# A change to a kernel

A Trainium2 kernel in raw Bass. Each change is traced through the code before it is run; then its result is given, and at the end why.

## The inputs

From the reference program:

~~~python
D_MODEL = 1024
BATCH = 1
SEQ = 1024
DEPTH = 1
DEC_BATCH = 8
DEC_SEQ = 1
PAST_LEN = 8192
PAGE_SIZE = 128
D_MLSTM = D_MODEL // 2
N_HEADS = 4
DK = D_MLSTM // N_HEADS
DV = DK
CHUNK = 128
D_CONV = D_MODEL - D_MLSTM
CONV_W = 31
D_IN = 4 * D_MLSTM + 2 * N_HEADS + 2 * D_CONV
N_GROUPS = 4
EXP_PER_GROUP = 8
N_EXPERTS = N_GROUPS * EXP_PER_GROUP
TOP_K = 2
D_EXPERT = 256
EPS = 1e-6
kernel_name = "hymba_mlstm_conformer_hiermoe_step"
_drawn_inputs = setup_inputs
def setup_inputs(seed: int = 0) -> dict:
    key = jax.random.key(seed)
    ks = jax.random.split(key, 32)
    f32 = jnp.float32
    def nrm(k, shape, scale):
        return jax.random.normal(k, shape, f32) * scale
    return {
        "x_prompt": nrm(ks[0], (BATCH, SEQ, D_MODEL), 1.0),
        "x_sample": nrm(ks[1], (DEC_BATCH, DEC_SEQ, D_MODEL), 1.0),
        "c_prompt": nrm(ks[2], (BATCH, D_MODEL), 1.0),
        "c_sample": nrm(ks[3], (DEC_BATCH, D_MODEL), 1.0),
        "state_mlstm_C": nrm(ks[4], (DEPTH, DEC_BATCH, N_HEADS, DK, DV), 0.1),
        "state_mlstm_n": nrm(ks[5], (DEPTH, DEC_BATCH, N_HEADS, DK), 0.1),
        "state_mlstm_m": nrm(ks[6], (DEPTH, DEC_BATCH, N_HEADS), 1.0),
        "cache_conv": nrm(ks[7], (DEPTH, DEC_BATCH, CONV_W - 1, D_CONV), 0.5),
        "w_ada": nrm(ks[8], (DEPTH, D_MODEL, 6 * D_MODEL), 0.5 * D_MODEL ** -0.5),
        "b_ada": nrm(ks[9], (DEPTH, 6 * D_MODEL), 0.02),
        "norm1_g": 1.0 + nrm(ks[10], (DEPTH, D_MODEL), 0.05),
        "w_in": nrm(ks[11], (DEPTH, D_MODEL, D_IN), D_MODEL ** -0.5),
        "b_igate": nrm(ks[12], (DEPTH, N_HEADS), 0.1),
        "b_fgate": 3.0 + nrm(ks[13], (DEPTH, N_HEADS), 0.5),
        "mh_norm_g": 1.0 + nrm(ks[14], (DEPTH, N_HEADS, DV), 0.05),
        "w_dw": nrm(ks[15], (DEPTH, CONV_W, 1, D_CONV), CONV_W ** -0.5),
        "b_dw": nrm(ks[16], (DEPTH, D_CONV), 0.02),
        "conv_ln_g": 1.0 + nrm(ks[17], (DEPTH, D_CONV), 0.05),
        "conv_ln_b": nrm(ks[18], (DEPTH, D_CONV), 0.02),
        "w_out": nrm(ks[19], (DEPTH, D_MODEL, D_MODEL), D_MODEL ** -0.5),
        "norm2_g": 1.0 + nrm(ks[20], (DEPTH, D_MODEL), 0.05),
        "w_grp_router": nrm(ks[21], (DEPTH, D_MODEL, N_GROUPS), D_MODEL ** -0.5),
        "b_grp_router": nrm(ks[22], (DEPTH, N_GROUPS), 0.01),
        "w_exp_router": nrm(ks[23], (DEPTH, D_MODEL, N_EXPERTS), D_MODEL ** -0.5),
        "b_exp_router": nrm(ks[24], (DEPTH, N_EXPERTS), 0.01),
        "w_gate": nrm(ks[25], (DEPTH, N_EXPERTS, D_MODEL, D_EXPERT), D_MODEL ** -0.5),
        "w_up": nrm(ks[26], (DEPTH, N_EXPERTS, D_MODEL, D_EXPERT), D_MODEL ** -0.5),
        "w_down": nrm(ks[27], (DEPTH, N_EXPERTS, D_EXPERT, D_MODEL), D_EXPERT ** -0.5),
        "final_g": 1.0 + nrm(ks[28], (D_MODEL,), 0.05),
    }
def setup_inputs(seed=0):
    import zlib
    import numpy as np
    out = dict(_drawn_inputs(seed))
    spreads = {}
    factors = {'mh_norm_g': 5.838,
     'b_dw': 6.632,
     'conv_ln_g': 6.049,
     'conv_ln_b': 8.0,
     'norm2_g': 3.067,
     'b_grp_router': 8.0,
     'b_exp_router': 8.0}
    for name, (base, spread) in spreads.items():
        noise = np.random.default_rng([zlib.crc32(name.encode()), seed]).standard_normal(out[name].shape)
        drawn = base * np.exp(spread * noise) if base else spread * noise
        out[name] = __import__('jax').numpy.asarray(drawn.astype(out[name].dtype))
    for name, factor in factors.items():
        out[name] = (out[name] * factor).astype(out[name].dtype)
    return out
~~~

## The kernel

This version passes the check below. Parts that the changes do not touch are left out, as marked.

~~~python
from contextlib import ExitStack
import concourse.bass as bass
from concourse import mybir
F32 = mybir.dt.float32
F32R = mybir.dt.float32r
BF16 = mybir.dt.bfloat16
I32 = mybir.dt.int32
ALU = mybir.AluOpType
ACT = mybir.ActivationFunctionType
AXX = mybir.AxisListType.X
P = 128
D = 1024
KD = D // P
T = 1024
NC_ = T // P
S = 8
NT = NC_ + 1
# ... lines 18 to 23 left out
PAD = CW - 1
# ... lines 25 to 34 left out
NG, EPG, NE, FE = 4, 8, 32, 256
# ... lines 36 to 38 left out
MT = NE + NOV + 2
# ... lines 40 to 44 left out
NAG = 6 * D // AG
MB = 6 * D // P
STEPS = {
# ... lines 48 to 50 left out
    "DVE": (
        "modr_zero dve_consts lists_zero c9T_ready u_ready rows_in sB_ready conv_sum centred "
        "conv_scaled snew_ready sh_ready ssq_ready feats_ready mlstm_done stage1_over gmax_ready "
# ... lines 54 to 60 stand in the diff
STEP = {name: (engine, n + 1) for engine, names in STEPS.items() for n, name in enumerate(names.split())}
class Chain:
    def __init__(self, eng, sem):
        self.eng, self.sem, self.n, self.base = eng, sem, 0, None
# ... lines 65 to 77 left out
def build(nc, x_prompt, x_sample, c_prompt, c_sample, C0, n0, m0, cache, w_ada, b_ada, norm1_g, w_in,
          b_ig, b_fg, mh_g, w_dw, b_dw, cln_g, cln_b, w_out, norm2_g, w_grp, b_grp, w_er, b_er,
          w_gate, w_up, w_down, final_g,
# ... lines 81 to 84 left out
    x2_dram = nc.dram_tensor("x2_scratch", (NTOK, D), F32, kind="Internal").ap()
    h2_dram = nc.dram_tensor("h2_scratch", (NTOK, D), F32, kind="Internal").ap()
    list_dram = nc.dram_tensor("token_list", (P * MT, 1), I32, kind="Internal").ap()
    ye_dram = nc.dram_tensor("expert_results", (2 * NTOK, D), F32, kind="Internal").ap()
    with ExitStack() as ctx:
        sems = {}
        def sem(name):
            if name not in sems:
                sems[name] = ctx.enter_context(nc.semaphore(name))
            return sems[name]
        def step(name):
            return sem("steps_" + STEP[name][0])
        def after(name):
            return STEP[name][1]
# ... lines 99 to 101 left out
        def mark():
            marks_used[0] += 1
            return marks[0:1, marks_used[0] - 1:marks_used[0]]
        def sb(scope, name, shape, dt=F32):
            return scope.enter_context(nc.sbuf_tensor(name, shape, dt))
# ... lines 107 to 111 left out
        ctx.enter_context(nc.allow_non_contiguous_dma(reason="vectors of 32 and 512 elements, turned"))
        ps = ctx.enter_context(nc.psum_tensor("ps", [P, 8, 512], F32))
        marks = sb(ctx, "marks", [1, 64])
        rowmask = sb(ctx, "rowmask", [P, 1])
        ident = sb(ctx, "ident", [P, P])
        ones = sb(ctx, "ones", [P, P])
        ustrict = sb(ctx, "ustrict", [P, P])
        identb = sb(ctx, "identb", [P, P], BF16)
        causal = sb(ctx, "causal", [P, P], BF16)
        epst = sb(ctx, "epst", [P, 1])
        vT = sb(ctx, "vT", [P, NV])
        wdT = sb(ctx, "wdT", [P, CB, CW])
        modT = sb(ctx, "modT", [P, MB, 9])
        A1 = sb(ctx, "A1", [P, KD, 9])
        A2 = sb(ctx, "A2", [P, KD, 9])
        bi = sb(ctx, "bi", [H, 1])
        bf = sb(ctx, "bf", [H, 1])
        ssq = sb(ctx, "ssq", [P, 2, 2])
        logits = sb(ctx, "logits", [P, NT, NR])
        wts = sb(ctx, "wts", [P, 2, NT])
        slots = sb(ctx, "slots", [P, 2, NT], I32)
        sidx = sb(ctx, "sidx", [P, 2, NT], I32)
        tokid = sb(ctx, "tokid", [P, 2, NT], I32)
        lists = sb(ctx, "lists", [P, MT], I32)
        glists = sb(ctx, "glists", [P, MT], I32)
        gcur = sb(ctx, "gcur", [P, 2, 1], I32)
        scur = sb(ctx, "scur", [P, 2, 1], I32)
        passed = sb(ctx, "passed", [1, 2])
        ovx = sb(ctx, "ovx", [1, NOV + 2], I32)
        nov = sb(ctx, "nov", [1, 1], I32)
# ... lines 142 to 149 left out
        c9 = sb(stA, "c9", [9, D])
        vecs = sb(stA, "vecs", [NV, P])
        wdw = sb(stA, "wdw", [CW, CB * P])
        xt = sb(stA, "xt", [P, 2, D])
        xn = sb(stA, "xn", [P, 2, D])
        taken = D + P + CB * P + 4 * D
# ... lines 156 to 180 left out
        wout = sb(st1, "wout", [P, KD, D])
        wr = sb(st1, "wr", [P, KD, NR])
        rbias = sb(st1, "rbias", [P, NR])
        bcv = sb(st1, "bcv", [P, 3, D])
# ... lines 185 to 207 left out
        stL.close()
        x2 = sb(st1, "x2", [P, 2, D])
# ... lines 210 to 215 stand in the diff
        ehi = sb(st2, "ehi", [P, 2, KD, 2 * FE], F32R)
# ... lines 217 to 222 stand in the diff
        ga_ = sb(stR, "ga_", [P, NT, NG])
        gb_ = sb(stR, "gb_", [P, NT, NG])
# ... lines 225 to 232 left out
        r9 = sb(stR, "r9", [P, 10, NT])
        ovc = sb(stR, "ovc", [1, NOV + 2, NE])
# ... lines 235 to 241 stand in the diff
        hid = sb(st2, "hid", [P, FE])
        thi = sb(st2, "thi", [P, 2, P], F32R)
        tlo = sb(st2, "tlo", [P, 2, P], F32R)
        ysb = sb(st2, "ysb", [P, 2, D])
        st2.close()
# ... lines 247 to 254 stand in the diff
        C0_CONV = 4 * H * DH + 2 * H
        SPLITS = NZ // 4
# ... lines 257 to 266 left out
        def bc(ap, n):
            return ap.broadcast_to([P, H, n])
        def hb(ap):
            return ap.rearrange("p (h b) -> p h b", h=H)
        TAILS, MEAN, YB, BB = 4, 6, 6, (6, 0)
        def c0(b, h):
            return z[:, U0 + b // 2, ((b % 2) * H + h) * DH:((b % 2) * H + h + 1) * DH]
        def bcs(i):
            return z[0:S, U0 + i, 0:D]
        def on_all(h, n):
            return ident[0:n, h:h + 1].broadcast_to([n, P])
        def gate_rows(dve, chain):
            dve.wait_ge(sem("gates_ready"), 2)
            dve.wait_ge(step("softplus_ready"), after("softplus_ready"))
            chain(dve.scalar_tensor_tensor(out=gf[:, :], in0=gf[:, :], scalar=0.0, in1=gt[:, :], op0=ALU.min,
                                           op1=ALU.subtract))
# ... lines 283 to 290 left out
            chain(dve.tensor_tensor(negM[:, :], brow[:, 0:T], mrow[:, 0:T], ALU.subtract))
            chain.last(dve.tensor_tensor(rows_[0:H, :].rearrange("h (c t) -> h c t", c=NC_),
                                         negM[:, :].rearrange("h (c t) -> h c t", c=NC_),
                                         mprev[:, :].rearrange("h (c o) -> h c o", o=1).broadcast_to([H, NC_, P]), ALU.add))
            chain(dve.tensor_tensor(gt[:, 0:T], gi[:, 0:T], brow[:, 0:T], ALU.subtract))
# ... lines 296 to 300 left out
            chain.last(dve.tensor_tensor(srow[:, 1, :], srow[:, 1, :], mrow[:, T:NTOK], ALU.subtract))
            chain.last(dve.tensor_tensor(srow[:, 0, :], gi[:, T:NTOK], mrow[:, T:NTOK], ALU.subtract))
            chain.last(dve.tensor_scalar(srow[:, 2, :], mrow[:, T:NTOK], -1.0, None, ALU.mult))
            chain.wait()
            dve.memset(mark(), 0.0).then_inc(step("rows_in"), 1)
        def act_rest(act, chain):
            def signal(name):
                chain.wait()
                act.activation(mark(), epst[0:1, 0:1], ACT.Copy).then_inc(step(name) if name in STEP else sem(name), 1)
            act.wait_ge(step("tails_ps"), after("tails_ps"))
            act.activation(utail[:, :], ps[0:PAD, TAILS, :], ACT.Copy).then_inc(sem("tails_ready"), 1)
            act.activation(usam[:, :], ps[0:S, TAILS + 1, :], ACT.Copy).then_inc(sem("tails_ready"), 1)
            act.wait_ge(step("centred"), after("centred"))
            act.activation(z[:, U0:U0 + CB, PAD:ZW], z[:, GB0:GB0 + CB, PAD:ZW], ACT.Square).then_inc(step("squares"), 1)
            def conv_rstd():
                act.wait_ge(step("sumsq_ps"), after("sumsq_ps"))
                chain.last(act.activation(crstd[:, 0:T], ps[:, MEAN:MEAN + 2, :].rearrange("p b n -> p (b n)"), ACT.Ln,
                                          bias=epst[:, :], scale=1.0 / (CB * P)))
                chain(act.activation(crstd[:, T:NTOK], ps[:, 5, 0:S], ACT.Ln, bias=epst[:, :], scale=1.0 / (CB * P)))
# ... lines 320 to 327 left out
            def broadcasts(k, out):
                for i in range(3):
                    act.wait_ge(sem("bcv_ps"), 3 * k + i + 1)
                    n = (P, S)[k]
                    act.activation(out(i), ps[0:n, BB[k]:BB[k] + 2, :].rearrange("p b n -> p (b n)"), ACT.Copy)\
                       .then_inc(sem("bcv_ready"), 1)
            def sample_stage(c):
                if c == 0:
                    act.wait_ge(step("vtok_ps"), after("vtok_ps"))
                    act.activation(vtok[:, :], ps[0:S, 1, :], ACT.Copy).then_inc(step("vtok_ready"), 1)
                if c == 2:
                    act.wait_ge(step("nnew_ps"), after("nnew_ps"))
                    act.activation(ntok[:, :], ps[0:S * H, 1, 128:128 + DH], ACT.Copy).then_inc(step("nnew_ready"), 1)
                if c in (2, 3):
                    act.wait_ge(step("qc_ps"), after("qc_ps"))
                    for b in range(4 * c - 8, 4 * c - 4):
                        for h in range(H):
                            act.activation(c0(b, h), c0(b, h), ACT.Copy, scale=sB[:, h, 1, b:b + 1])\
                               .then_inc(sem("c0_scaled"), 1)
                if c == 3:
                    act.wait_ge(step("svar_ps"), after("svar_ps"))
                    chain(act.activation(sm[:, 8, :], ps[:, 0, 384:416], ACT.Ln, bias=epst[:, :], scale=1.0 / DH))
                    act.activation(sm[:, 8, :], sm[:, 8, :], ACT.Exp, scale=-0.5).then_inc(step("srstd_ready"), 1)
# ... lines 351 to 353 left out
            def tile_stats(i, n):
# ... lines 355 to 357 left out
                chain(act.activation(ssq[0:n, b, 1:2], ssq[0:n, b, 0:1], ACT.Ln, bias=epst[0:n, :], scale=1.0 / D))
                act.activation(ssq[0:n, b, 1:2], ssq[0:n, b, 1:2], ACT.Exp, scale=-0.5).then_inc(sem("rs2_ready"), 1)
            def tile_h2T(i, n):
# ... lines 361 to 363 left out
                act.activation(h2T[:, :, 0:n],
                               ps[:, 6:8, :].rearrange("p a (k n) -> p (a k) n", k=4)[:, :, 0:n], ACT.Copy)\
                   .then_inc(sem("h2T_ready"), 1)
            for c in range(NC_):
# ... lines 368 to 376 left out
                act.activation(vaug[:, :, 0:DH], ps[:, 3, :].rearrange("p (h d) -> p h d", h=H), ACT.Copy)\
# ... lines 378 to 381 left out
                for h in range(H):
                    act.activation(n2s[:, h, :], ps[:, h // 2, (h % 2) * VA:(h % 2) * VA + VA], ACT.Copy,
# ... lines 384 to 391 left out
                chain(act.activation(lst[:, 2, :], bag[:, :, 1], ACT.Ln, bias=epst[:, :]))
# ... lines 393 to 405 left out
        def dve_rest(dve, chain):
            def signal(name):
                chain.wait()
                dve.memset(mark(), 0.0).then_inc(step(name) if name in STEP else sem(name), 1)
# ... lines 410 to 432 left out
            for k in range(3):
                a, b = (PAD + 512 * k, PAD + 512 * (k + 1)) if k < 2 else (SC, ZW)
                src = ps[:, MEAN + k, :] if k < 2 else ps[:, 5, 0:S]
# ... lines 436 to 453 left out
            def sample_stage(c):
# ... lines 455 to 489 left out
                if c == 4:
                    dve.wait_ge(step("srstd_ready"), after("srstd_ready"))
# ... lines 492 to 587 left out
            dve.memset(mark(), 0.0).then_inc(step("mlstm_done"), 1)
# ... lines 589 to 595 left out
        def pe_rest(pe):
# ... lines 597 to 619 left out
            def broadcasts(k):
                for i, (src, at) in enumerate(((modT, 2 * KD), (A2, 0), (modT, 3 * KD))):
                    if i:
                        pe.wait_ge(sem("bcv_ready"), 3 * k + i)
                    for q in range(KD):
                        if k == 0:
                            out = ps[:, BB[0] + q // 4, (q % 4) * P:(q % 4 + 1) * P]
                            lhs = src[:, at + q, 0:1].broadcast_to([P, P])
                        else:
                            out, lhs = ps[0:S, BB[1] + q // 4, (q % 4) * P:(q % 4 + 1) * P], src[:, at + q, 1:9]
                        mm = pe.matmul(out, lhs, ident[:, :], start=True, stop=True)
                    mm.then_inc(sem("bcv_ps"), 1)
            def sample_stage(c):
                pe.wait_ge(sem("n2_ready"), 4 * (c + 1))
                if c == 0:
                    pe.wait_ge(sem("n0_in"), 16)
                    pe.transpose(ps[:, 0, 0:S * H], ntok[:, :], ident[0:S * H, 0:S * H]).then_inc(step("n0T_ps"), 1)
                    for h in range(H):
                        mm = pe.transpose(ps[0:S, 1, h * DH:(h + 1) * DH], z[:, V0 + h, SC:ZW], ident[:, :])
# ... lines 639 to 647 left out
                if c == 2:
                    pe.transpose(ps[0:S * H, 1, 128:128 + DH], sm[:, 11, :], ident[:, :]).then_inc(step("nnew_ps"), 1)
# ... lines 650 to 652 left out
                if c in (3, 4, 5, 6):
                    for b in (2 * c - 6, 2 * c - 5):
                        if c == 3:
                            pe.wait_ge(step("srstd_ready"), after("srstd_ready"))
# ... lines 657 to 664 left out
            def out_proj(i, n):
# ... lines 666 to 674 left out
                for k in range(KD):
                    if k >= H:
                        lhs = z[:, GB0 + k - H, PAD + i * P:PAD + i * P + n]
                    else:
                        lhs = featT[:, i % 2, k, :] if i < NC_ else featS[:, k, :]
                    for a in range(2):
                        mm = pe.matmul(ps[0:n, bank + a, :], lhs, wout[:, k, a * 512:(a + 1) * 512],
                                       start=(k == 0), stop=(k == KD - 1))
                mm.then_inc(sem("y_ps"), 1)
            def h2_transpose(i, n):
                pe.wait_ge(sem("h2_ready"), i + 1)
                for k in range(KD):
                    mm = pe.transpose(ps[:, 6 + k // 4, (k % 4) * P:(k % 4) * P + n], h2[0:n, k * P:(k + 1) * P],
                                      ident[0:n, 0:n])
# ... lines 689 to 701 left out
            for c in range(NC_):
# ... lines 703 to 711 left out
                pe.matmul(ps[:, 1, :], identb[:, :], causal[:, :].rearrange("p (o n) -> p o n", o=1).broadcast_to([P, H, P]),
# ... lines 713 to 717 left out
                for h in range(H):
                    mm = pe.transpose(ps[:, 3, h * P:(h + 1) * P], z[:, V0 + h, tok], ident[:, :])
                mm.then_inc(sem("v_ps"), 1)
                for h in range(H):
                    mm = pe.transpose(ps[:, 2, h * P:(h + 1) * P], z[:, K0 + h, tok], ident[:, :])
# ... lines 723 to 759 left out
                for h in range(H):
                    mm = pe.transpose(ps[:, 4, h * P:(h + 1) * P], hn[:, h, :], ident[:, :])
# ... lines 762 to 767 left out
            router(NC_ - 1, P)
            h2_transpose(NC_, S)
# ... lines 770 to 794 stand in the diff
                e = sp.value_load(ovx[0:1, bass.ds(j, 1)], min_val=0, max_val=NE - 1)
                weights(sp, e, b, free)
# ... lines 797 to 799 left out
            with sp.Fori(PAIRS, PAIRS + NOV // 2) as r:
                with sp.If(np_ + PAIRS > r):
# ... lines 802 to 808 stand in the diff
                if t >= 2:
                    sp.wait_ge(sem(f"y_out{b}"), 16 * (t // 2))
                sp.dma_start(xf[0:m, b, :], x2_dram[t * P:t * P + m, :]).then_inc(sem(f"xf_in{b}"), 16)
# ... lines 812 to 819 stand in the diff
            for s, v in (("out_done", 16 * 4), ("m_out", 32), ("c_out", 64), ("state_out", 32), ("x2_out1", 16 * 4),
                         ("h2_out", 16 * NT), ("y_out0", 16 * 5), ("y_out1", 16 * 4)):
# ... lines 822 to 825 left out
        def moe_pool(pool, chain):
            pool.wait_ge(step("lists_zero"), after("lists_zero"))
# ... lines 828 to 833 stand in the diff
                for c in range(2):
# ... lines 835 to 840 stand in the diff
                pool.tensor_copy(gcur[:, b, :], glists[:, bass.ds(e, 1)]).then_inc(sem("gcur_ready"), 1)
                pool.wait_ge(sem("gcur_ready"), e * 2 + 1)
                pool.tensor_tensor(passed[0:1, 0:1], ones[0:1, 0:1], ones[0:1, 0:1], ALU.add).then_inc(sem("gcur_ready"), 1)
                pool.wait_ge(sem("h2_out"), 16 * NT)
                pool.indirect_dma_start(out=xg[:, b, :], out_offset=None, in_=h2_dram,
                                        in_offset=bass.IndirectOffsetOnAxis(ap=gcur[:, b, :], axis=0),
                                        bounds_check=NTOK - 1, oob_is_err=False).then_inc(sem(f"xg_in{b}"), 16)
            def scatter(e, b, free):
                if free is not None:
                    pool.wait_ge(sem(f"ye_out{b}"), free)
                pool.tensor_copy(scur[:, b, :], lists[:, bass.ds(e, 1)]).then_inc(sem("scur_ready"), 1)
# ... lines 852 to 854 left out
                pool.indirect_dma_start(out=ye_dram, in_=ysb[:, b, :], in_offset=None,
                                        out_offset=bass.IndirectOffsetOnAxis(ap=scur[:, b, :], axis=0),
                                        bounds_check=2 * NTOK - 1, oob_is_err=False).then_inc(sem(f"ye_out{b}"), 16)
            def dlo_part(e, b):
# ... lines 859 to 872 stand in the diff
                dlo_part(2 + b, b)
                gather(4 + b, b, 3 + b)
                scatter(1 + b, 1 - b, 16 if b else None)
            def expert(e, b, free):
                dlo_part(e, b)
                gather(e + 2, b, e + 1)
                scatter(e - 1, 1 - b, free)
            with pool.Fori(2, PAIRS) as r:
# ... lines 881 to 884 left out
            with pool.Fori(PAIRS, PAIRS + NOV // 2) as r:
                with pool.If(np_ + PAIRS > r):
                    for b in range(2):
                        expert(r * 2 + b, b, r * 16 + (16 * b - 16))
            scatter(np_ * 2 + (NE - 1), 1, np_ * 16 + 16 * (PAIRS - 1))
        def moe_act(act, chain):
            act.wait_ge(step("gmax_ready"), after("gmax_ready"))
            act.activation(gb_[:, :, :], gb_[:, :, :], ACT.Exp).then_inc(step("gexp_ready"), 1)
            act.wait_ge(step("ediff_ready"), after("ediff_ready"))
            act.activation(r9[:, 5, :], r9[:, 5, :], ACT.Exp).then_inc(step("eexp_ready"), 1)
            def e_hi(e, b, landed, free):
                act.wait_ge(sem(f"w_in{b}"), landed)
                if free is not None:
                    act.wait_ge(sem("gu_ps"), free)
                act.activation(ehi[:, b, :, :], eraw[:, b, :, :], ACT.Copy).then_inc(sem("ehi_ready"), 1)
            def d_hi(e, b, free):
                if free is not None:
                    act.wait_ge(sem("down_ps"), free)
                act.activation(dhi[:, b, :, :], draw[:, b, :, :], ACT.Copy).then_inc(sem("ehi_ready"), 1)
            def x_hi(e, b):
                act.wait_ge(sem("xgT_ps"), e + 1)
                act.activation(xhi[:, b, :, :], ps[:, 0:2, :].rearrange("p a (k n) -> p (a k) n", k=4), ACT.Copy)\
                   .then_inc(sem("xhi_ready"), 1)
            def silu(e):
                act.wait_ge(sem("gu_ps"), e + 1)
                act.activation(gs[:, :], ps[:, 2, 0:FE], ACT.Silu).then_inc(sem("gs_ready"), 1)
            def t_hi(e):
                act.wait_ge(sem("hidT_ps"), e + 1)
                act.activation(thi[:, :, :], ps[:, 3, 0:2 * P].rearrange("p (j n) -> p j n", j=2), ACT.Copy)\
                   .then_inc(sem("thi_ready"), 1)
            def y_copy(e, b, free):
                act.wait_ge(sem("down_ps"), e + 1)
# ... lines 917 to 923 stand in the diff
            x_hi(0, 0)
            silu(0)
            x_hi(1, 1)
            t_hi(0)
            def expert(e, b, landed, free):
# ... lines 929 to 931 left out
                y_copy(e - 1, 1 - b, free)
# ... lines 933 to 936 left out
            with act.Fori(2, PAIRS) as r:
# ... lines 938 to 941 left out
            with act.Fori(PAIRS, PAIRS + NOV // 2) as r:
                with act.If(np_ + PAIRS > r):
                    for b in range(2):
                        expert(r * 2 + b, b, r * 48 + (48 + 48 * b), r * 16 - 16 + 16 * b)
# ... lines 946 to 958 stand in the diff
                if t >= 2:
                    act.wait_ge(sem(f"y_out{b}"), 16 * (t // 2))
                chain(act.activation(of[0:m, b, :], xf[0:m, b, :], ACT.Square, accum_out=ssq[0:m, b, 0:1]))
                chain(act.activation(ssq[0:m, b, 1:2], ssq[0:m, b, 0:1], ACT.Ln, bias=epst[0:m, :], scale=1.0 / D))
                act.activation(ssq[0:m, b, 1:2], ssq[0:m, b, 1:2], ACT.Exp, scale=-0.5).then_inc(sem("rf_ready"), 1)
        def moe_dve(dve, chain):
            def signal(name):
                chain.wait()
                dve.memset(mark(), 0.0).then_inc(step(name) if name in STEP else sem(name), 1)
            def by9(ap, n):
# ... lines 969 to 974 stand in the diff
            dve.wait_ge(step("iota_ready"), after("iota_ready"))
            chain(dve.tensor_copy(iot[:, :], ioti[:, :]))
# ... lines 977 to 985 left out
            chain(dve.tensor_tensor(gb_[:, :, :], lg, by9(r9[:, 0, :], NG), ALU.subtract))
            signal("gmax_ready")
            chain(dve.tensor_scalar(ga_[:, :, :], ga_[:, :, :], BIG, -BIG, ALU.mult, ALU.add))
            for g in range(NG):
                chain.last(dve.tensor_tensor(ex[:, :, g * EPG:(g + 1) * EPG], le[:, :, g * EPG:(g + 1) * EPG],
                                             ga_[:, :, g:g + 1].broadcast_to([P, NT, EPG]), ALU.add))
# ... lines 992 to 996 left out
            chain(dve.tensor_tensor(r9[:, 5, :], r9[:, 2, :], r9[:, 1, :], ALU.subtract))
            signal("ediff_ready")
            dve.wait_ge(step("gexp_ready"), after("gexp_ready"))
            chain(dve.tensor_reduce(r9[:, 3, :], gb_[:, :, :], AXX, ALU.add))
            dve.wait_ge(step("eexp_ready"), after("eexp_ready"))
# ... lines 1002 to 1022 left out
            chain(dve.tensor_tensor(ov[:, 2, :], ov[:, 1, :], ov[:, 0, :], ALU.subtract))
            chain(dve.tensor_tensor(ov[:, 2, :], ov[:, 2, :], iot[:, :], ALU.subtract))
# ... lines 1025 to 1034 left out
            chain.last(dve.tensor_scalar(sidx[:, :, :], slots[:, :, :], P - 1, None, ALU.bitwise_and))
            chain(dve.tensor_scalar(sloti[:, :, :], slots[:, :, :], 7, None, ALU.logical_shift_right))
# ... lines 1037 to 1042 stand in the diff
            chain(dve.tensor_reduce(ovf[:, :], ovc[:, :, :], AXX, ALU.add))
            chain(dve.tensor_scalar(ovf[:, :], ovf[:, :], float(NE - 1), None, ALU.min))
            chain.last(dve.tensor_copy(ovx[:, :], ovf[:, :]))
            chain(dve.tensor_copy(nov[:, :], ov[0:1, 1, NE - 1:NE]))
# ... lines 1047 to 1060 stand in the diff
                                  xhi[:, b, :, :].bitcast(F32), ALU.subtract).then_inc(sem("xlo_ready"), 1)
            def hidden(e):
                dve.wait_ge(sem("gs_ready"), e + 1)
                dve.tensor_tensor(hid[:, :].rearrange("t (j p) -> t p j", j=2), gs[:, :].rearrange("t (p j) -> t p j", j=2),
                                  ps[:, 2, FE:2 * FE].rearrange("t (p j) -> t p j", j=2), ALU.mult).then_inc(sem("hid_ready"), 1)
            def t_lo(e):
                dve.wait_ge(sem("thi_ready"), e + 1)
                dve.tensor_tensor(tlo[:, :, :], ps[:, 3, 0:2 * P].rearrange("p (j n) -> p j n", j=2),
                                  thi[:, :, :].bitcast(F32), ALU.subtract).then_inc(sem("tlo_ready"), 1)
            def y_copy(e, b, free):
                dve.wait_ge(sem("down_ps"), e + 1)
# ... lines 1072 to 1079 stand in the diff
            t_lo(0)
            def expert(e, b, free):
                split_lo(e + 1, 1 - b)
                hidden(e)
                x_lo(e + 1, 1 - b)
                y_copy(e - 1, 1 - b, free)
# ... lines 1086 to 1088 left out
            with dve.Fori(2, PAIRS) as r:
# ... lines 1090 to 1092 left out
            with dve.Fori(PAIRS, PAIRS + NOV // 2) as r:
                with dve.If(np_ + PAIRS > r):
                    for b in range(2):
                        expert(r * 2 + b, b, r * 16 - 16 + 16 * b)
            y_copy(np_ * 2 + (NE - 1), 1, np_ * 16 + 16 * (PAIRS - 1))
            for b in range(2):
# ... lines 1099 to 1105 stand in the diff
                dve.wait_ge(sem(f"y12_in{b}"), 16 * (t // 2 + 1))
                ya, yb = y12[0:m, b, 0, :], y12[0:m, b, 1, :]
                chain(dve.tensor_scalar(ya, ya, wts[0:m, 0, t:t + 1], None, ALU.mult))
                chain(dve.scalar_tensor_tensor(out=ya, in0=yb, scalar=wts[0:m, 1, t:t + 1], in1=ya, op0=ALU.mult, op1=ALU.add))
                chain(dve.tensor_tensor(ya, ya, g2b[0:m, t // NC_, :], ALU.mult))
# ... lines 1111 to 1113 left out
                dve.scalar_tensor_tensor(out=of[0:m, b, :], in0=xf[0:m, b, :], scalar=ssq[0:m, b, 1:2], in1=fgb[0:m, :],
                                         op0=ALU.mult, op1=ALU.mult).then_inc(sem("of_ready"), 1)
        def moe_pe(pe):
# ... lines 1117 to 1120 left out
            def x_transpose(e, b, landed):
                pe.wait_ge(sem(f"xg_in{b}"), landed)
                pe.wait_ge(sem("xlo_ready"), e)
                for k in range(KD):
                    mm = pe.transpose(ps[:, k // 4, (k % 4) * P:(k % 4 + 1) * P], xg[:, b, k * P:(k + 1) * P], ident[:, :])
                mm.then_inc(sem("xgT_ps"), 1)
            def gate_up(e, b):
                pe.wait_ge(sem("xlo_ready"), e + 1)
                pe.wait_ge(sem("ehi_ready"), e * 2 + 1)
                pe.wait_ge(sem("elo_ready"), e + 1)
                pe.wait_ge(sem("hid_ready"), e)
                for i, (x, w) in enumerate(((xhi, ehi), (xlo, ehi), (xhi, elo))):
# ... lines 1133 to 1136 left out
            def hid_transpose(e):
                pe.wait_ge(sem("hid_ready"), e + 1)
                pe.wait_ge(sem("tlo_ready"), e)
                for j in range(2):
                    mm = pe.transpose(ps[:, 3, j * P:(j + 1) * P], hid[:, j * P:(j + 1) * P], ident[:, :])
                mm.then_inc(sem("hidT_ps"), 1)
            def down(e, b, free):
                pe.wait_ge(sem("tlo_ready"), e + 1)
                pe.wait_ge(sem("dlo_ready"), e + 1)
                if free is not None:
                    pe.wait_ge(sem("y_sb"), free)
                for a in range(2):
                    for i, (x, w) in enumerate(((thi, dhi), (tlo, dhi), (thi, dlo))):
                        for j in range(2):
# ... lines 1151 to 1157 stand in the diff
            hid_transpose(0)
            def expert(e, b, landed, free):
                gate_up(e, b)
                x_transpose(e + 1, 1 - b, landed)
                down(e - 1, 1 - b, free)
# ... lines 1163 to 1165 left out
            with pe.Fori(2, PAIRS) as r:
# ... lines 1167 to 1170 left out
            with pe.Fori(PAIRS, PAIRS + NOV // 2) as r:
                with pe.If(np_ + PAIRS > r):
# ... lines 1173 to 1186 stand in the diff
            def load(dst, src, s):
                sp.dma_start(dst, src).then_inc(sem(s), 16)
# ... lines 1189 to 1214 left out
            def w_in_load(m, u, col):
                sp.wait_ge(sem("z_done"), m * 4 + 2 * u)
                sp.dma_start(wraw[:, u, :, :], w_in_v[:, :, bass.ds(m * 512 + (col + 256 * u), 256)])\
# ... lines 1218 to 1231 left out
            with sp.Fori(CROUNDS + 2, SPLITS) as m:
# ... lines 1233 to 1239 left out
            load(rbias[:, 0:NG], b_grp.rearrange("(o n) -> o n", o=1).broadcast_to([P, NG]), "wr_in")
            load(rbias[:, NG:NR], b_er.rearrange("(o n) -> o n", o=1).broadcast_to([P, NE]), "wr_in")
# ... lines 1242 to 1273 left out
        def _(pool):
            chain = Chain(pool, sem("pool_chain"))
            pool.memset(ident[:, :], 0.0).then_inc(sem("pool_chain"), 1)
# ... lines 1277 to 1281 left out
            for m in (ident, identb):
# ... lines 1283 to 1289 left out
            def lo(j, u, v):
                pool.wait_ge(sem("whi_ready"), j + 1)
                block = slice(v * P, (v + 1) * P)
                pool.tensor_tensor(wlo[:, u, :, block], wraw[:, u, :, block], whi[:, v, :, :].bitcast(F32), ALU.subtract)\
                    .then_inc(sem("wlo_ready"), 1)
            lo(0, 0, 0)
            for k in range(1, KD, 2):
                pool.wait_ge(sem("hhi_done"), k + 1)
                pool.tensor_tensor(hlo[:, k, :], hf[:, k, :], hhi[:, k, :].bitcast(F32), ALU.subtract)\
                    .then_inc(sem("hlo_odd"), 1)
            def lo_rounds(first, end):
                with pool.Fori(first, end) as m:
# ... lines 1302 to 1307 left out
            pool.memset(mark(), 0.0).then_inc(step("gate_zeroed"), 1)
            lo_rounds(GROUND - 1, GROUND)
            pool.wait_ge(sem("ghi_ready"), 2)
            for i in range(2):
                pool.tensor_tensor(glo[:, :, 32 * i:32 * i + H], wgt[:, :, i * H:(i + 1) * H],
                                   ghi[:, :, 32 * i:32 * i + H].bitcast(F32), ALU.subtract)\
# ... lines 1314 to 1319 left out
        def _(act):
# ... lines 1321 to 1325 left out
            for t in range(NT):
# ... lines 1327 to 1331 left out
                chain(act.activation(ssq[0:n, b, 1:2], ssq[0:n, b, 0:1], ACT.Ln, bias=epst[0:n, :], scale=1.0 / D))
                act.activation(ssq[0:n, b, 1:2], ssq[0:n, b, 1:2], ACT.Exp, scale=-0.5).then_inc(sem("rstd_ready"), 1)
            def mod_rows(g):
# ... lines 1335 to 1339 left out
                for j in range(4):
                    act.activation(modr[32 * j:32 * j + 9, :], ps[32 * j:32 * j + 9, ACC[g], :], ACT.Copy)\
# ... lines 1342 to 1347 left out
            def evac(j, v):
                act.wait_ge(sem("z_done"), j + 3)
                act.activation(z[:, bass.ds(j, 1), PAD:ZW].rearrange("p o (c n) -> p (o c) n", c=3),
                               ps[:, 3 * v:3 * v + 3, 0:TW], ACT.Copy).then_inc(sem("z_evac"), 1)
# ... lines 1352 to 1357 left out
            for _ in range(2):
                act.activation(mark(), epst[0:1, 0:1], ACT.Copy).then_inc(sem("z_evac"), 1)
            hi(0, 0, 0, 16)
            mod_rows(0)
            for k in range(KD):
                act.wait_ge(sem("hf_ready"), k + 1)
                act.activation(hhi[:, k, :], hf[:, k, :], ACT.Copy).then_inc(sem("hhi_done"), 1)
# ... lines 1365 to 1383 left out
            act.activation(mark(), epst[0:1, 0:1], ACT.Copy).then_inc(sem("gates_ready"), 1)
# ... lines 1385 to 1394 left out
            act.activation(mark(), epst[0:1, 0:1], ACT.Copy).then_inc(step("srow_ready"), 1)
# ... lines 1396 to 1409 left out
        def _(dve):
            chain = Chain(dve, sem("dve_chain"))
            dve.memset(modr[:, :], 0.0).then_inc(step("modr_zero"), 1)
            dve.memset(epst[:, :], EPS).then_inc(step("dve_consts"), 1)
            dve.memset(lists[:, :], NOTOK).then_inc(step("lists_zero"), 1)
# ... lines 1415 to 1460 left out
            for k in range(KD):
                hp = hf[:, k, 0:T]
                dve.tensor_scalar(hp, hp, A1[:, k, 0:1], modT[:, k, 0:1], ALU.mult, ALU.add).then_inc(sem("hf_ready"), 1)
# ... lines 1464 to 1470 left out
            dve.memset(mark(), 0.0).then_inc(step("u_ready"), 1)
# ... lines 1472 to 1607 left out
~~~

## The check

Each version is built for the chip and then run in the instruction-level simulator with its race detector on. The run must end, and the outputs must be finite and agree with the reference within bounds. A version can fail by a data race, a semaphore race, a deadlock, NaN or inf, wrong values, a read of memory that it has not written, or a refusal by the build. The simulator fills memory that was never written with NaN and refuses most reads of bytes that still belong to an earlier tile.

## Change 1, to the kernel above

~~~diff
--- before.py
+++ after.py
@@ -54,7 +54,7 @@
         "ediff_ready mask_ready sidx_ready nov_ready glists_ready experts_go experts_done"),
     "ACT": (
         "csilu softplus_ready srow_ready squares crstd_ready vtok_ready conv_done nnew_ready "
-        "srstd_ready gexp_ready eexp_ready g2b_ready"),
+        "srstd_ready gexp_ready eexp_ready"),
     "POOL": (
         "gate_zeroed iota_ready"),
 }
@@ -210,6 +210,8 @@
         h2 = sb(st1, "h2", [P, D])
         h2T = sb(st1, "h2T", [P, KD, P])
         st1.close()
+        g2b = sb(ctx, "g2b", [P, 2, D])
+        fgb = sb(ctx, "fgb", [P, D])
         st2 = ExitStack()
         eraw = sb(st2, "eraw", [P, 2, KD, 2 * FE])
         draw = sb(st2, "draw", [P, 2, 2, D])
@@ -217,6 +219,7 @@
         elo = sb(st2, "elo", [P, 2, KD, 2 * FE], F32R)
         dhi = sb(st2, "dhi", [P, 2, 2, D], F32R)
         dlo = sb(st2, "dlo", [P, 2, 2, D], F32R)
+        xg = sb(st2, "xg", [P, 2, D])
         stR = ExitStack()
         iot = sb(stR, "iot", [P, NE])
         ioti = sb(stR, "ioti", [P, NE], I32)
@@ -235,7 +238,6 @@
         ovf = sb(stR, "ovf", [1, NOV + 2])
         sloti = sb(stR, "sloti", [P, 2, NT], I32)
         stR.close()
-        xg = sb(st2, "xg", [P, 2, D])
         xhi = sb(st2, "xhi", [P, 2, KD, P], F32R)
         xlo = sb(st2, "xlo", [P, 2, KD, P], F32R)
         gs = sb(st2, "gs", [P, FE])
@@ -247,8 +249,6 @@
         st3 = ExitStack()
         y12 = sb(st3, "y12", [P, 2, 2, D])
         xf = sb(st3, "xf", [P, 2, D])
-        g2b = sb(st3, "g2b", [P, 2, D])
-        fgb = sb(st3, "fgb", [P, D])
         of = sb(st3, "of", [P, 2, D])
         st3.close()
         w_in_v = w_in.rearrange("(k p) n -> p k n", p=P)
@@ -770,25 +770,30 @@
             router(NC_, S)
             moe_pe(pe)
         PAIRS = NE // 2
-        def weights(sp, e, b, free):
-            def part(dst, w):
-                src = w[bass.ds(e, 1), :, :].rearrange("o (p k) f -> p (o k) f", p=P)
-                sp.dma_start(dst, src).then_inc(sem(f"w_in{b}"), 16)
+        def gate_up_load(sp, e, b, free):
             if free is not None:
                 sp.wait_ge(sem("elo_ready"), free)
-            part(eraw[:, b, :, 0:FE], w_gate)
-            part(eraw[:, b, :, FE:2 * FE], w_up)
+            for i, w in enumerate((w_gate, w_up)):
+                sp.dma_start(eraw[:, b, :, i * FE:(i + 1) * FE],
+                             w[bass.ds(e, 1), :, :].rearrange("o (p k) f -> p (o k) f", p=P)).then_inc(sem(f"w_in{b}"), 16)
+        def down_load(sp, e, b, free):
             if free is not None:
                 sp.wait_ge(sem("dlo_ready"), free)
-            part(draw[:, b, :, :], w_down)
+            sp.dma_start(draw[:, b, :, :], w_down[bass.ds(e, 1), :, :].rearrange("o (p k) f -> p (o k) f", p=P))\
+              .then_inc(sem(f"w_in{b}"), 16)
+        def weights(sp, e, b, free):
+            gate_up_load(sp, e, b, free)
+            down_load(sp, e, b, free)
         def moe_loads(sp):
             sp.wait_ge(sem("h2_ready"), NT)
             for e in range(2):
                 weights(sp, e, e, None)
-            sp.wait_ge(step("sidx_ready"), after("sidx_ready"))
-            sp.wait_ge(sem("list_done"), 16 * 2 * NT)
-            sp.dma_start(lists[:, :], list_dram.rearrange("(p m) o -> p (m o)", p=P)).then_inc(sem("lists_in"), 16)
-            with sp.Fori(1, PAIRS) as r:
+            sp.dma_start(fgb[:, :], final_g.rearrange("(o n) -> o n", o=1).broadcast_to([P, D])).then_inc(sem("fg_in"), 16)
+            for e in (2, 3):
+                gate_up_load(sp, e, e - 2, e - 1)
+            for e in (2, 3):
+                down_load(sp, e, e - 2, e - 1)
+            with sp.Fori(2, PAIRS) as r:
                 for b in range(2):
                     weights(sp, r * 2 + b, b, r * 2 - 1 + b)
             def further(j, b, free):
@@ -802,7 +807,6 @@
                     for b in range(2):
                         further(r * 2 + (b + 1 - NE), 1 - b, r * 2 + b)
             sp.wait_ge(step("experts_done"), after("experts_done"))
-            sp.dma_start(fgb[:, :], final_g.rearrange("(o n) -> o n", o=1).broadcast_to([P, D])).then_inc(sem("fg_in"), 16)
             sp.wait_ge(sem("x2_out0"), 16 * 5)
             for t in range(NT):
                 b, m = t % 2, rows[t]
@@ -812,8 +816,6 @@
                 sp.dma_start(y12[0:m, b, :, :].rearrange("p c n -> p (c n)"),
                              ye_dram[2 * t * P:2 * (t * P + m), :].rearrange("(t c) n -> t (c n)", c=2))\
                   .then_inc(sem(f"y12_in{b}"), 16)
-                if t == 0:
-                    sp.wait_ge(step("g2b_ready"), after("g2b_ready"))
                 if t >= 1:
                     y_out(sp, t - 1)
             y_out(sp, NT - 1)
@@ -828,6 +830,7 @@
             pool.dma_start(list_dram.rearrange("(p m) o -> p (m o)", p=P), lists[:, :]).then_inc(sem("list_init"), 16)
             pool.wait_ge(step("stage1_over"), after("stage1_over"))
             pool.iota(ioti[:, :], pattern=[[1, NE]], base=0, channel_multiplier=0).then_inc(step("iota_ready"), 1)
+            pool.memset(xg[:, :, :], 0.0).then_inc(sem("xg_zero"), 1)
             pool.wait_ge(sem("list_init"), 16)
             pool.wait_ge(step("sidx_ready"), after("sidx_ready"))
             for t in range(NT):
@@ -835,6 +838,8 @@
                     pool.indirect_dma_start(
                         out=list_dram, out_offset=bass.IndirectOffsetOnAxis(ap=sidx[0:rows[t], c, t:t + 1], axis=0),
                         in_=tokid[0:rows[t], c, t:t + 1], in_offset=None).then_inc(sem("list_done"), 16)
+            pool.wait_ge(sem("list_done"), 16 * 2 * NT)
+            pool.dma_start(lists[:, :], list_dram.rearrange("(p m) o -> p (m o)", p=P)).then_inc(sem("lists_in"), 16)
             def gather(e, b, free):
                 if free is not None:
                     pool.wait_ge(sem("xgT_ps"), free)
@@ -859,14 +864,13 @@
                 pool.wait_ge(sem("ehi_ready"), e * 2 + 2)
                 pool.tensor_tensor(dlo[:, b, :, :], draw[:, b, :, :], dhi[:, b, :, :].bitcast(F32), ALU.subtract)\
                     .then_inc(sem("dlo_ready"), 1)
-            pool.memset(xg[:, :, :], 0.0).then_inc(sem("xg_zero"), 1)
+            dlo_part(0, 0)
             pool.wait_ge(sem("xg_zero"), 1)
             pool.wait_ge(step("glists_ready"), after("glists_ready"))
             for b in range(2):
                 gather(b, b, None)
-            dlo_part(0, 0)
+            dlo_part(1, 1)
             gather(2, 0, 1)
-            dlo_part(1, 1)
             gather(3, 1, 2)
             scatter(0, 0, None)
             for b in range(2):
@@ -917,7 +921,11 @@
                 if free is not None:
                     act.wait_ge(sem(f"ye_out{b}"), free)
                 act.activation(ysb[:, b, 0:512], ps[:, 4 + 2 * b, :], ACT.Copy).then_inc(sem("y_sb"), 1)
-            act.wait_ge(step("experts_go"), after("experts_go"))
+            for k in range(2):
+                act.wait_ge(sem("g2b_ps"), k + 1)
+                m = (S, P)[k]
+                act.activation(g2b[0:m, 1 - k, :], ps[0:m, 4 + 2 * k:6 + 2 * k, :].rearrange("p b n -> p (b n)"), ACT.Copy)\
+                   .then_inc(sem("g2b_ready"), 1)
             for b in range(2):
                 e_hi(b, b, 48, None)
                 d_hi(b, b, None)
@@ -946,13 +954,6 @@
             y_copy(np_ * 2 + (NE - 1), 1, np_ * 16 + 16 * (PAIRS - 1))
             act.wait_ge(step("experts_done"), after("experts_done"))
             act.preload_act_table_set(LNEXP)
-            for k in range(2):
-                act.wait_ge(sem("g2b_ps"), k + 1)
-                m = (S, P)[k]
-                act.activation(g2b[0:m, 1 - k, :], ps[0:m, 4 + 2 * k:6 + 2 * k, :].rearrange("p b n -> p (b n)"), ACT.Copy)\
-                   .then_inc(sem("g2b_copied"), 1)
-            act.wait_ge(sem("g2b_copied"), 2)
-            act.activation(mark(), epst[0:1, 0:1], ACT.Copy).then_inc(step("g2b_ready"), 1)
             for t in range(NT):
                 b, m = t % 2, rows[t]
                 act.wait_ge(sem("xsum_ready"), t + 1)
@@ -969,6 +970,10 @@
                 return ap.rearrange("p (t o) -> p t o", o=1).broadcast_to([P, NT, n])
             def cols(ap, n):
                 return ap.rearrange("p (o n) -> p o n", o=1).broadcast_to([P, NT, n])
+            def split_lo(e, b):
+                dve.wait_ge(sem("ehi_ready"), e * 2 + 1)
+                dve.tensor_tensor(elo[:, b, :, :], eraw[:, b, :, :], ehi[:, b, :, :].bitcast(F32), ALU.subtract)\
+                   .then_inc(sem("elo_ready"), 1)
             for s, v in (("state_out", 32), ("x2_out0", 16 * 5), ("x2_out1", 16 * 4), ("h2_out", 16 * NT)):
                 dve.wait_ge(sem(s), v)
             signal("stage1_over")
@@ -1037,6 +1042,8 @@
             chain(dve.tensor_scalar(sidx[:, :, :], sidx[:, :, :], MT, None, ALU.mult))
             chain(dve.tensor_tensor(sidx[:, :, :], sidx[:, :, :], sloti[:, :, :], ALU.add))
             signal("sidx_ready")
+            for b in range(2):
+                split_lo(b, b)
             for j in range(NOV + 2):
                 chain.last(dve.tensor_scalar(ovc[:, j, :], ov[0:1, 1, :], float(j), None, ALU.is_le))
             chain.wait()
@@ -1047,14 +1054,9 @@
             chain(dve.tensor_scalar(nov[:, :], nov[:, :], 1, None, ALU.add))
             chain(dve.tensor_scalar(nov[:, :], nov[:, :], 1, None, ALU.logical_shift_right))
             signal("nov_ready")
-            dve.wait_ge(sem("list_done"), 16 * 2 * NT)
             dve.wait_ge(sem("lists_in"), 16)
             dve.tensor_scalar(glists[:, :], lists[:, :], 1, None, ALU.logical_shift_right).then_inc(step("glists_ready"), 1)
             signal("experts_go")
-            def split_lo(e, b):
-                dve.wait_ge(sem("ehi_ready"), e * 2 + 1)
-                dve.tensor_tensor(elo[:, b, :, :], eraw[:, b, :, :], ehi[:, b, :, :].bitcast(F32), ALU.subtract)\
-                   .then_inc(sem("elo_ready"), 1)
             def x_lo(e, b):
                 dve.wait_ge(sem("xhi_ready"), e + 1)
                 dve.tensor_tensor(xlo[:, b, :, :], ps[:, 0:2, :].rearrange("p a (k n) -> p (a k) n", k=4),
@@ -1072,8 +1074,6 @@
                 if free is not None:
                     dve.wait_ge(sem(f"ye_out{b}"), free)
                 dve.tensor_copy(ysb[:, b, 512:D], ps[:, 5 + 2 * b, :]).then_inc(sem("y_sb"), 1)
-            for b in range(2):
-                split_lo(b, b)
             x_lo(0, 0)
             hidden(0)
             x_lo(1, 1)
@@ -1099,7 +1099,7 @@
                 dve.wait_ge(sem(f"ye_out{b}"), np_ * 16 + 16 * PAIRS)
                 dve.wait_ge(sem(f"xg_in{b}"), np_ * 16 + 16 * (PAIRS + 1))
             dve.memset(mark(), 0.0).then_inc(step("experts_done"), 1)
-            dve.wait_ge(step("g2b_ready"), after("g2b_ready"))
+            dve.wait_ge(sem("g2b_ready"), 2)
             dve.wait_ge(sem("fg_in"), 16)
             for t in range(NT):
                 b, m = t % 2, rows[t]
@@ -1151,7 +1151,14 @@
                             mm = pe.matmul(ps[:, 4 + 2 * b + a, :], x[:, j, :], w[:, b, j, a * 512:(a + 1) * 512],
                                            start=(i + j == 0), stop=(i == 2 and j == 1))
                 mm.then_inc(sem("down_ps"), 1)
-            pe.wait_ge(step("experts_go"), after("experts_go"))
+            for k in range(2):
+                n_ = (S, P)[k]
+                for q in range(KD):
+                    lhs = modT[:, 5 * KD + q, 1:9] if k == 0 else modT[:, 5 * KD + q, 0:1].broadcast_to([P, P])
+                    mm = pe.matmul(ps[0:n_, 4 + 2 * k + q // 4, (q % 4) * P:(q % 4 + 1) * P], lhs, ident[:, :],
+                                   start=True, stop=True)
+                mm.then_inc(sem("g2b_ps"), 1)
+            pe.wait_ge(sem("g2b_ready"), 2)
             x_transpose(0, 0, 16)
             gate_up(0, 0)
             x_transpose(1, 1, 16)
@@ -1173,14 +1180,6 @@
                     for b in range(2):
                         expert(r * 2 + b, b, r * 16 + (16 + 16 * b), r * 4 + (2 * b - 4))
             down(np_ * 2 + (NE - 1), 1, np_ * 4 + 2 * (NE - 2))
-            pe.wait_ge(step("experts_done"), after("experts_done"))
-            for k in range(2):
-                n_ = (S, P)[k]
-                for q in range(KD):
-                    lhs = modT[:, 5 * KD + q, 1:9] if k == 0 else modT[:, 5 * KD + q, 0:1].broadcast_to([P, P])
-                    mm = pe.matmul(ps[0:n_, 4 + 2 * k + q // 4, (q % 4) * P:(q % 4 + 1) * P], lhs, ident[:, :],
-                                   start=True, stop=True)
-                mm.then_inc(sem("g2b_ps"), 1)
         block = ctx.enter_context(nc.Block())
         @block.sync
         def _(sp):
~~~

### Trace

1. Hunks in order:
 - `STEPS["ACT"]` loses its last name, `g2b_ready`.
 - `g2b` (8 KiB) and `fgb` (4 KiB) move from `st3` to `ctx`, after `st1.close()`.
 - `xg` moves ahead of `stR`.
 - `st3` keeps `y12`, `xf`, `of`.
 - SP: loads are split into `gate_up_load` and `down_load`; experts 2 and 3 are peeled; `fgb` is loaded early; the `lists` load leaves SP; the `g2b_ready` wait goes.
 - Pool: early `xg` memset, the `lists` DMA, `dlo_part` earlier.
 - ACT: `experts_go` wait dropped; g2b copies from banks 4-7 moved before the experts.
 - DVE: `split_lo` moved ahead of `ovc`; `list_done` wait dropped; `g2b_ready` becomes a plain semaphore.
 - PE: `experts_go` wait dropped; g2b matmuls moved to the front, followed by a wait for `g2b_ready` 2.

2. Names and counts. `g2b_ready` was the last ACT step, so its removal renumbers nothing. The printed users of `step("g2b_ready")` on ACT, DVE and SP are all removed or changed. The new semaphore receives two ACT increments, and PE and DVE both wait for 2. DVE's step order stays sidx, nov, glists, experts_go, experts_done, as listed in `STEPS`. Closed.

3. Space. `st2` holds eraw 32, draw 16, ehi 32, elo 32, dhi 16, dlo 16, xg 8, xhi 8, xlo 8, gs/hid/thi/tlo 4 and ysb 8, which is 180 KiB. The 12 KiB of `g2b` and `fgb` makes 192 KiB. Printed `ctx` tensors come to about 7 KiB (modT 1728 B, logits about 1.3 KiB, ident/ones/ustrict 1.5 KiB, the rest small). That is about 199 KiB against the 208 KiB the Trainium skill gives as usable. Some `ctx` lines may be among those left out, but the margin exceeds 5 KiB. No failure is visible.

4. Do the shifted addresses hit live stage-1 data? `fgb` takes base+8 to 12 KiB, bytes that the old `eraw` took at the same point in SP's order, after `h2_ready` NT. `eraw` is now 12-44 KiB and `draw` 44-60 KiB, so only 48-60 KiB is newly written that early. The layout at 156-180 is left out. `z` is used throughout stage 1 and, at roughly 100 KiB, cannot sit in `ctx` beside `st2`; a place in the low part of the reused region fits. Its consumers there (scores, values, `out_proj`) precede the last `h2`, because that `h2` needs `y_ps`. No conflict follows from printed lines.

5. Other early writers to the reused region. ACT's g2b and ehi writes follow its waits on `gmax_ready` and `ediff_ready`, and DVE signals those after `signal("stage1_over")`, itself after `state_out`, `x2_out0`, `x2_out1` and `h2_out`. Pool's `xg` memset and dlo follow `wait_ge(step("stage1_over"))`. elo is written by DVE itself after that point. The removed `experts_go` wait is not needed for these.

6. `xg` against `stR`. Formerly `xg` shared bytes with `stR`; now `xg` is below it and `xhi` onward shares them. First writer: `x_hi(0,0)` waits `xgT_ps` 1, which needs `xg_in0` 16, which needs `gather(0)` after `glists_ready`. DVE increments that after `signal("nov_ready")`, whose `chain.wait()` covers the last read of `ov`, the copy into `nov`. `ovc`, `ovf` and `sloti` are read earlier still. So every `stR` reader ends before `xhi` is written. The memset of `xg` is separated from the gathers by `xg_zero` 1.

7. The list path. Pool issues 18 scatters, waits `list_done` 16*2*NT = 288, then issues the `lists` DMA. The earlier DMA that read `lists` is closed by `list_init` 16. DVE waits `lists_in` 16, which implies `list_done`. Pool's `tensor_copy(scur..., lists...)` follows `glists_ready`, hence `lists_in`. A DMA issued from GpSimd is plain SWDGE and legal. Closed.

8. Is there a cycle among SP, ACT, DVE and Pool?
 - SP loads 0 and 1 freely. `w_in0` and `w_in1` each reach 48.
 - ACT, after g2b, gives `ehi_ready` 1, 2, 3, 4 (e_hi 0, d_hi 0, e_hi 1, d_hi 1).
 - DVE `split_lo(0)` needs 1 and `split_lo(1)` needs 3; `elo_ready` becomes 2.
 - SP `gate_up_load(2)` needs elo 1 and (3) needs elo 2. `down_load(2)` needs dlo 1 from `dlo_part(0,0)`, which needs `ehi_ready` 2. `down_load(3)` needs dlo 2, from `dlo_part(1,1)` after two gathers, which need `glists_ready`.
 - DVE reaches glists without any SP load beyond experts 0 and 1.
 No cycle. `gather(2,0,1)` then waits for the first x_transpose, which PE issues after `g2b_ready` 2 and `xg_in0` 16.

9. Can `w_in0` mix? `gate_up_load(2)` starts only after `elo_ready` 1, hence after ACT passed `w_in0` 48. Its two DMAs and `down_load(2)` make 96. `eraw[0]` has been read by both ehi and elo by then, and `draw[0]` by dhi and dlo when dlo is 1. For a middle trip, r=8 and b=0: expert 16 waits for elo and dlo at 15, the old formula. The last trip, r=15 and b=1, waits for 30. Closed.

10. PSUM. k=0 writes partitions 0-7 of banks 4 and 5; k=1 writes all partitions of banks 6 and 7. ACT copies 4-5 while PE writes 6-7, different banks. Experts use banks 4-7 in `down`, and PE has waited `g2b_ready` 2 before `x_transpose(0,0,16)`. `start=True` on each q piece clears bits but not data, and each piece is one complete matmul.

11. Can the new early matmuls meet stage-1 readers of banks 4-7? Banks 6 and 7 held `h2_transpose` output, read by ACT into `h2T`, which the last router consumes. Out-projection output was read before the last h2, and PE waited `h2_ready` NT. `hn` in bank 4 was consumed before the out-projection. The router's own bank and the evacuation of its last result are in left-out lines, as are the first lines of `moe_pe`. If that bank were 4 or 5 with no wait, DVE's read of logits would meet PE's write. The printed lines do not decide it.

12. Removed `experts_go` waits and `np_`. The register loads are in left-out lines; `nov_ready` is a separate step, raised after `nov` and `ovx` are written. The gap after the main Fori is four lines on ACT, PE and Pool and three on DVE, which fits a wait plus a load on the first three. No fault is shown.

13. Final stage. `y12`, `xf` and `of` now cover 12-44 KiB, exactly `eraw`; SP waits `experts_done` before loading. `g2b` and `fgb` lie below and stay untouched. DVE waits `g2b_ready` 2 and `fg_in` 16. Values are the same: g2b[0:S,1] for samples and g2b[:,0] for prompt tokens, as `t // NC_` selects.

14. Weighing. No printed line gives a failure. The riskiest new access is PE's early write of banks 4-7: experts are held off by `pe.wait_ge(sem("g2b_ready"), 2)`, and banks 6-7 by the order of `h2T`; the router's bank remains the doubt. The likely alternative is a data race there. The forecast is a pass.

Verdict before the run: it passes the check (chance of passing: 69 in 100).

### Result

The version passed the check.

## Why change 1 passed

A near version failed with a data race:

~~~text
RaceCondition: Single-core race (core 0)
WRITE(xg) without proper synchronization with prior op WRITE(ioti) which is Pool instruction #49, but this WRITE is only synchronized with Pool instructions through #47.
Prior Instruction I-556 :  PL Iota wait:S[steps_DVE]>=16 out=[dt.int32@ioti_set:[[32, 128], [1, 32]]] pattern=[[1, 32]] base=0 channel_multiplier=0  update:S[steps_POOL]++1
Current Instruction I-557 :  PL Memset out=[dt.float32@xg_set:[[2048, 128], [1, 2048]]] mode=Const constant=0  update:S[xg_zero]++1
~~~

From that version to this one:

~~~diff
--- before.py
+++ after.py
@@ -220,4 +220,5 @@
         dhi = sb(st2, "dhi", [P, 2, 2, D], F32R)
         dlo = sb(st2, "dlo", [P, 2, 2, D], F32R)
+        xg = sb(st2, "xg", [P, 2, D])
         stR = ExitStack()
         iot = sb(stR, "iot", [P, NE])
@@ -238,5 +239,4 @@
         sloti = sb(stR, "sloti", [P, 2, NT], I32)
         stR.close()
-        xg = sb(st2, "xg", [P, 2, D])
         xhi = sb(st2, "xhi", [P, 2, KD, P], F32R)
         xlo = sb(st2, "xlo", [P, 2, KD, P], F32R)
~~~

The fragile place is Pool's early `pool.memset(xg[:, :, :], 0.0)`. It directly follows `pool.iota(ioti[:, :], ...)` with no wait between them, while DVE builds routing data in the `stR` tensors.

The declaration `xg = sb(st2, "xg", [P, 2, D])` before `stR = ExitStack()` keeps it right. `xg` then has 8 KiB of its own, and `iot`, `ioti` and the rest start above it.

In the near version `xg` was declared after `stR.close()` and reused those bytes. The message names that pair: WRITE(xg) by the Memset against WRITE(ioti) by the Iota, Pool instruction #49, with synchronization only through #47. The rule comes from the message: issue order on Pool does not order two writes to the same bytes. DVE's `tensor_copy(iot, ioti)` and its later `stR` writes were also unordered with that memset (not run as a reported pair).

In the starting kernel `xg` shared the bytes too. There the memset stood after `pool.wait_ge(step("sidx_ready"), ...)`, which DVE raises after its `iota_ready` wait. That covered the Iota and the DVE accesses up to that signal.

The buffers now reusing `stR` bytes start with `xhi`, whose first write needs `xgT_ps`, hence `glists_ready`, which follows `nov_ready`.

The trace in hindsight. The forecast was right. Step 6 decided it with "now `xg` is below it and `xhi` onward shares them". It did not examine the Iota just before the Memset; for that Memset it checked only `xg_zero` against the gathers, and step 14 ranked the PSUM banks as riskiest instead. Recounted: 180 KiB for `st2` plus 12, 288 for `list_done`, 15 and 30 for the load waits, 12-44 KiB for `st3`. Step 4 guessed where `z` lies, step 11 rested on the router's left-out bank, and step 12 on left-out register loads. The run reported no fault from any of them in the simulator; the chip was not run.

To carry over. When a write is moved earlier to hide its cost, list the tensors whose bytes its buffer reuses and check that each one's last access is ordered before the new position, including the preceding instruction on the same Pool queue; otherwise the write needs a wait or an explicit drain before it that covers that access, or the buffer needs bytes of its own.
